# A change to a kernel

A Trainium2 kernel in Tile for eight cores. Each change is traced through the code before it is run; then its result is given, and at the end why.

## The inputs

From the reference program:

~~~python
D_MODEL = 2048
BATCH = 1
SEQ = 512
DEPTH = 1
DIFF_HEADS = 4
DIFF_QK_DIM = 64
DIFF_V_DIM = 2 * DIFF_QK_DIM
DIFF_WIDTH = DIFF_HEADS * DIFF_V_DIM
DIFF_QK_COLS = DIFF_HEADS * 2 * DIFF_QK_DIM
SWA_Q_HEADS = 8
SWA_KV_HEADS = 2
SWA_GROUP = SWA_Q_HEADS // SWA_KV_HEADS
SWA_HEAD_DIM = 64
SWA_WINDOW = 128
SWA_WIDTH = SWA_Q_HEADS * SWA_HEAD_DIM
SWA_KV_COLS = SWA_KV_HEADS * SWA_HEAD_DIM
RWKV_HEADS = 16
RWKV_HEAD_DIM = 64
RWKV_WIDTH = RWKV_HEADS * RWKV_HEAD_DIM
DECAY_LORA = 96
ICLR_LORA = 96
GATE_LORA = 256
RWKV_COLS = 3 * RWKV_WIDTH + DECAY_LORA + ICLR_LORA + GATE_LORA
MIX_WIDTH = DIFF_WIDTH + SWA_WIDTH + RWKV_WIDTH
IN_COLS = 2 * DIFF_QK_COLS + DIFF_WIDTH + SWA_WIDTH + 2 * SWA_KV_COLS + RWKV_COLS
FFN_HIDDEN = (8 * D_MODEL + 3 * 256 - 1) // (3 * 256) * 256
ALIBI_HEADS = DIFF_HEADS + SWA_Q_HEADS
Q_BLOCK = 128
NORM_EPS = 1e-5
RWKV_GN_EPS = 64e-5
NEG_INF = -1e30
kernel_name = 'hybrid_diffattn_swa_sink_rwkv7_swiglu'
~~~

The reference program's inputs, by name, type and shape, before any split over the cores:

~~~text
x: bfloat16 [1, 512, 2048]
attn_norm_g: bfloat16 [1, 2048]
w_in: bfloat16 [1, 2048, 5824]
diff_lambda: bfloat16 [1, 4, 64]
diff_subln_g: bfloat16 [1, 128]
swa_sinks: bfloat16 [1, 8]
rwkv_mu: bfloat16 [1, 3520]
rwkv_w0: bfloat16 [1, 1024]
rwkv_w2: bfloat16 [1, 96, 1024]
rwkv_a0: bfloat16 [1, 1024]
rwkv_a2: bfloat16 [1, 96, 1024]
rwkv_g2: bfloat16 [1, 256, 1024]
rwkv_k_k: bfloat16 [1, 1024]
rwkv_k_a: bfloat16 [1, 1024]
rwkv_r_k: bfloat16 [1, 16, 64]
rwkv_ln_w: bfloat16 [1, 1024]
rwkv_ln_b: bfloat16 [1, 1024]
w_out: bfloat16 [1, 2048, 2048]
ffn_norm_g: bfloat16 [1, 2048]
w_gate_up: bfloat16 [1, 2048, 11264]
w_down: bfloat16 [1, 5632, 2048]
final_norm_g: bfloat16 [2048]
~~~

## The kernel

This version passes the check below. Parts that the changes do not touch are left out, as marked.

~~~python
import collections
import contextlib
import functools
import ml_dtypes
import numpy as np
import concourse.bass as bass
from concourse import mybir
BF = mybir.dt.bfloat16
F32 = mybir.dt.float32
ALU = mybir.AluOpType
ACT = mybir.ActivationFunctionType
AX = mybir.AxisListType
GROUP = [list(range(8))]
C0 = float(np.exp(-0.5))
RW0 = 2304
SYNC = mybir.DependencyInfo(mybir.DependencyClass.Sync, mybir.DependencyReason.DATA)
def input_shard_spec():
# ... lines 18 to 27 left out
    for n in ("w2", "a2", "g2"):
        spec["rwkv_" + n] = (None, None, eight)
    return spec
def _constants():
    i = np.arange(128)
    j = np.arange(64)
# ... lines 34 to 36 left out
    ident = np.eye(128)
    parts = [
# ... lines 39 to 46 left out
        np.ones((128, 128)),
    ]
    pack = np.concatenate(parts, axis=1).astype(ml_dtypes.bfloat16)
    sel = np.zeros((128, 8, 128))
    for q in range(8):
        for p in range(16):
            sel[p::16, q, p * 8 + q] = 1.0
    sel = sel.reshape(128, 1024).astype(ml_dtypes.bfloat16)
    samep = ((i[:, None] // 8) == (i[None, :] // 8)).astype(np.float32)
    idx = np.arange(1, 13)
    m = 2.0 ** (-8.0 * idx / 12)
    di = np.arange(2, 12, 3)
    si = np.setdiff1d(np.arange(12), di)
    bias = np.zeros((8, 128, 2, 1024), np.float32)
    keys = np.concatenate([np.arange(256), np.arange(512)])[None, :]
    slot = (np.arange(768) >= 256)[None, :]
# ... lines 63 to 69 stand in the diff
                np.where((d2 >= 0) & (d2 < 128), -m[si[r]] * d2, -1e30),
            ],
            axis=1,
        ).astype(np.float32)
        hi = full.astype(ml_dtypes.bfloat16).astype(np.float32)
        bias[r, :, 0] = hi
        bias[r, :, 1] = np.where(full < -1e29, 0.0, full - hi)
    bias = bias.reshape(1024, 2048).astype(ml_dtypes.bfloat16)
    return pack, sel, samep, bias
def kernel(tc, ins, outs):
    nc = tc.nc
    pid = nc.partition_id()
    pack, selc, fpack, biasc = _constants()
    cpk = nc.inline_tensor(pack, name="cpk")
    csl = nc.inline_tensor(selc, name="csl")
    cfp = nc.inline_tensor(fpack, name="cfp")
    cbi = nc.inline_tensor(biasc, name="cbi")
    st = contextlib.ExitStack()
    v, s, g, te = nc.vector, nc.scalar, nc.gpsimd, nc.tensor
    x = ins["x"]
    w_in = ins["w_in"]
    W0 = st.enter_context(tc.sbuf_pool(name="W0", bufs=1, side="left"))
    PS = st.enter_context(tc.psum_pool(name="PS", bufs=1))
    NB = {"u": 3, "f": 2, "t": 1, "l": 2}
    def bank(dt=F32, shape=(128, 512), tag="u"):
        return PS.tile(list(shape), dt, name="bank" + tag, tag="bank" + tag, bufs=NB[tag])
    flip = [0]
    def evac(out, in_):
        flip[0] ^= 1
        if flip[0]:
            v.tensor_copy(out, in_)
        else:
            s.copy(out, in_)
    def after(dma, trig):
        tc.add_manual_dep(dma.ins, trig.ins.name, SYNC, reason="turn on the DMA engines")
# ... lines 105 to 108 left out
    same64 = cb[:, 128:256]
    id64 = cb[:, 256:320]
    up2 = cb[:, 320:448]
# ... lines 112 to 118 left out
    def flat(name, off=0, n=128):
        return ins[name][:].flatten()[bass.ds(off, n)].rearrange("(p a) -> p a", a=1)
    v.memset(pcm[:], 0.0)
    nc.scalar.dma_start(out=pcm[0:56, 3:4], in_=flat("rwkv_mu", pid * 56 + 3072, 56))
    for n in (1, 0, 2):
        nc.scalar.dma_start(out=pcm[:, n : n + 1], in_=flat("rwkv_mu", pid * 128 + 1024 * n))
    nc.scalar.dma_start(out=cb[:, 128:768], in_=cpk[:, 128:768])
    xts = []
    for tb in range(4):
        nc.sync.dma_start(out=wd[:, tb, :], in_=x[0, tb * 128 : (tb + 1) * 128, :])
        xts.append(wd[:, tb, :])
    stP1 = contextlib.ExitStack()
    P1 = stP1.enter_context(tc.sbuf_pool(name="P1", bufs=1, side="right"))
    stP2 = contextlib.ExitStack()
    heads = (slice(0, 64), slice(64, 128))
    mixd = w0t("mixd", [128, 8, 2, 128])
    mixs = w0t("mixs", [128, 4, 512])
    w_o = w0t("w_o", [128, 16, 256])
    xs = w0t("xs", [128, 4, 256])
    bias = w0t("bias", [128, 2, 1024])
    rsb = w0t("rsb", [128, 512], F32)
# ... lines 140 to 143 left out
    dc = w0t("dc", [128, 32], F32)
    pc = w0t("pc", [128, 32], F32)
    pcb = w0t("pcb", [128, 14])
    pcl = w0t("pcl", [128, 6])
    pcf = w0t("pcf", [128, 6], F32)
    mixr = w0t("mixr", [128, 8, 512], tag="wide")
    P2 = stP2.enter_context(tc.sbuf_pool(name="P2", bufs=1, side="left"))
    xT = [P1.tile([128, 4, 512], BF, name="xT%d" % i) for i in range(4)]
    def wtile(off, n):
        return w_in[0, :, bass.ds(off, n)].rearrange("(c p) n -> p c n", p=128)
    def wt(name):
        return P1.tile([128, 16, 128], BF, name=name)
    wsqk_t, wva_t, wdk_t, wdq_t = wt("wsqk_t"), wt("wva_t"), wt("wdk_t"), wt("wdq_t")
    wv_t, wr_t, wk_t, wl_t = wt("wv_t"), wt("wr_t"), wt("wk_t"), wt("wl_t")
    hd = pid // 2
    half = pid % 2
    kvh = pid // 4
    pc_late = [(4, "r_k"), (5, "ln_w"), (6, "ln_b")]
    for n, nm in ((2, "k_k"), (0, "w0"), (1, "a0"), (3, "k_a")):
        g.dma_start(out=pcb[:, 5 + n : 6 + n], in_=flat("rwkv_" + nm))
    v.memset(wl_t[:, :, 56:64], 0.0)
# ... lines 165 to 171 stand in the diff
    v.memset(dc[:, 19:20], -0.5)
    v.memset(dc[:, 20:28], -0.5)
    mhalf = dc[:, 19:20]
    mhalf8 = dc[:, 20:28]
    v.memset(onesf[:], 1.0)
    scanm = P2.tile([128, 512], BF, name="scanm")
    v.memset(scanm[:], 1.0)
    v.memset(scanm[:].rearrange("p (c t) -> p c t", t=64)[:, :, 0:1], 0.0)
    v.tensor_copy(identf, ident)
    pcA = w0t("pcA", [128, 16], F32)
    pst = bank(BF, (128, 1024))
    te.transpose(pst[:, 0:16], prowA[:], ident[0:16, 0:16])
    v.tensor_copy(pcA[:], pst[:, 0:16])
    def spread(out, col, n, m):
        ps = bank(tag="l")
        w = 128 // m
        for c in range(n):
            for j in range(m):
                te.matmul(ps[j * w : j * w + w, c * 128 : c * 128 + 128],
                          lhsT=col(c, j).to_broadcast([128, w]), rhs=identf, start=True, stop=True)
        if out is not None:
            v.tensor_copy(out, ps[:])
        return ps
    ss4 = w0t("ss4", [128, 4], F32)
    for tb in range(4):
        junk = P2.tile([128, 2048], BF, name="junk", tag="pT")
        for c4 in range(4):
            pt = bank(BF, (128, 4, 128), tag="u" if c4 % 2 else "f")
# ... lines 200 to 216 stand in the diff
    with tc.issue_after(powi.ins):
        for n, nm in pc_late:
            g.dma_start(out=pcl[:, 2 + n - 4 : 3 + n - 4], in_=flat("rwkv_" + nm))
        g.dma_start(out=pcl[:, 5:6], in_=flat("diff_subln_g"))
        for m in range(2):
            g.dma_start(out=pcl[:, m : m + 1], in_=flat("ffn_norm_g", m * 128))
    with tc.issue_after(lastmul.ins):
        v.tensor_copy(pc[:, 2:5], pcm[:, 0:3])
        v.tensor_copy(pc[:, 13:14], pcm[:, 3:4])
        v.tensor_scalar(dc[:, 0:3], pc[:, 2:5], -1.0, 1.0, op0=ALU.mult, op1=ALU.add)
        v.tensor_scalar(dc[:, 3:4], pc[:, 13:14], -1.0, 1.0, op0=ALU.mult, op1=ALU.add)
    ffn_g = [pcf[:, m : m + 1] for m in range(2)]
    mu = [pc[:, 2 + i : 3 + i] for i in range(3)] + [pc[:, 13:14]]
    kk_c, ka_c = pc[:, 7:8], pc[:, 8:9]
    rk_c, lnw_c, lnb_c, g08 = [pcf[:, 2 + i : 3 + i] for i in range(4)]
    om = [dc[:, i : i + 1] for i in range(4)]
    w0h, a0h = dc[:, 4:5], dc[:, 5:6]
    c2, c1 = dc[:, 6:7], dc[:, 7:8]
    queue = collections.deque()
    def fill(us):
        while queue and us > 0:
            cost, fn = queue.popleft()
            fn()
            us -= cost
    def proj_parts(w, done, parts=4, cost=1.05):
        state = {}
        def part(i):
            if i == 0:
                state["ps"] = bank(tag="f")
            n = 16 // parts
            for c in range(i * n, i * n + n):
                te.matmul(state["ps"][:], lhsT=w[:, c, :], rhs=xT[c // 4][:, c % 4, :], start=(c == 0), stop=(c == 15))
            if i == parts - 1:
                done(state["ps"])
        return [(cost, functools.partial(part, i)) for i in range(parts)]
    def run(parts):
        for _, fn in parts:
            fn()
    tms = [P2.tile([128, 513], F32, name="tm%d" % i) for i in range(2)]
# ... lines 256 to 287 stand in the diff
        trig = cc.last_trigger
        cc.wait_inc(cc.sems[0], inc, acquire=[lall])
    lora_dst = {}
    for nm, n in (("w2", 2), ("a2", 3), ("g2", 5)):
        lora_dst[nm] = P2.tile([56, n, 128], BF, name=nm + "p")
        g.memset(lora_dst[nm][:], 0.0)
    def lora_rows(nm, slot0, first, count):
        done = 0
        while done < count:
            j = first + done
            slot, p = j // 56, j % 56
            n = min(56 - p, count - done)
            nc.sync.dma_start(
                out=lora_dst[nm][p : p + n, slot - slot0, :], in_=ins["rwkv_" + nm][0, done : done + n, :]
            )
# ... lines 303 to 335 stand in the diff
        ps = bank()
# ... lines 337 to 410 stand in the diff
        stt = P2.tile([128, 8], F32, name="stt", bufs=8)
        if sink is None:
            v.tensor_reduce(stt[:, 1:2], ps[:, 0:w], axis=AX.X, op=ALU.max, negate=True)
        else:
            v.tensor_reduce(stt[:, 0:1], ps[:, 0:w], axis=AX.X, op=ALU.max)
# ... lines 416 to 442 stand in the diff
    def values():
        pt = bank(BF, (128, 8, 128), tag="t")
# ... lines 445 to 451 stand in the diff
    oss = P2.tile([128, 4], F32, name="oss")
    od = P2.tile([128, 2, 128], BF, name="od")
    def d_out(qb):
        r0, r1 = got["d", qb, 0][1], got["d", qb, 1][1]
        po = bank(tag="f")
        for c in range(2):
            for kb in range(NK[qb]):
                te.matmul(po[:, c * 128 : c * 128 + 128], lhsT=pT[:, kb, qb * 2 + c, :], rhs=vvd[:, kb, :],
                          start=(kb == 0), stop=(kb == NK[qb] - 1))
        v.tensor_mul(r1[:, 6:7], r1[:, 5:6], nlam)
# ... lines 462 to 473 stand in the diff
        s.activation(od[:], pt[:], ACT.Copy, scale=g08)
        with tc.collective(replica_groups=GROUP, shared_outs=[mixd[:]], sems=1, stream="attention") as cc:
            inc = cc.remote_dma_broadcast_einops(
                mixd[:].rearrange("p r a b -> p r (a b)"), od[:].rearrange("p a b -> p (a b)"), remote_sem=cc.sems[0],
                repeat="R p f -> S p R f",
            )
            cc.wait_inc(cc.sems[0], inc, acquire=[mixd[:]])
    qTs = P2.tile([64, 512], BF, name="qTs")
    kTs = P2.tile([64, 512], BF, name="kTs")
    def s_qk(ps):
        v.scalar_tensor_tensor(qTs[:], ps[0:64, :], 0.125, rsb[0:64, :], op0=ALU.mult, op1=ALU.mult)
        v.tensor_mul(kTs[:], ps[64:128, :], rsb[64:128, :])
    pTs = P2.tile([128, 2, 512], BF, name="pTs")
    osw = P2.tile([64, 512], BF, name="osw")
# ... lines 488 to 498 stand in the diff
            qs = slice(qb * 128, qb * 128 + 128)
            kbs = [0] if qb == 0 else [qb - 1, qb]
            for i, kb in enumerate(kbs):
                te.matmul(po[0:64, qs], lhsT=vvs[:, kb, :], rhs=pTs[:, i, qs], start=(i == 0), stop=(i == len(kbs) - 1))
        s.copy(osw[:], po[0:64, :])
        with tc.collective(replica_groups=GROUP, shared_outs=[mixs[:]], sems=1, stream="window") as cc:
            inc = cc.remote_dma_broadcast_einops(
# ... lines 506 to 545 stand in the diff
    def grid(fn, tag="u"):
        ps = bank(F32, (128, 8, 64), tag)
        for h in heads:
            for c in range(8):
                fn(ps, h, c)
        return ps
    def pair(l, r):
        return grid(
            lambda ps, h, c: te.matmul(
# ... lines 555 to 565 stand in the diff
    def tokens(src, dst):
        pt = bank(BF, (128, 8, 64))
# ... lines 568 to 574 stand in the diff
            ps = bank(F32, (128, 4, 128))
            for h in heads:
# ... lines 577 to 631 stand in the diff
    pN = grid(
        lambda ps, h, c: build(ps, h, c, [(Bn[h, c, :], GW[h, c, 64:128]), (Kn[h, c, :], Vn[h, c, :])]), tag="l"
    )
    MT = unit("MT")
    psM = grid(lambda ps, h, c: te.matmul(ps[h, c, :], lhsT=GW[h, c, 0:64], rhs=Bn[h, c, :], start=True, stop=True))
    v.tensor_add(MT[:], psM[:], bc8(id64))
    psH = grid(lambda ps, h, c: te.matmul(ps[h, c, :], lhsT=GW[h, c, 0:64], rhs=MB[h, c, :], start=True, stop=True))
    HT = unit("HT")
    v.tensor_add(HT[:], psH[:], c64(ar[:, 1, :]))
# ... lines 641 to 675 stand in the diff
            )
    def finish_mix(c0, n):
        pt = bank(BF, (128, 4, 64))
        for i in range(n):
            for h in heads:
                te.transpose(pt[h, i, :], yn[h, c0 + i, :], ident[h, h])
        t = slice(c0 * 64, (c0 + n) * 64)
        v.scalar_tensor_tensor(
            bon[:, t], pt[:, 0:n, :].rearrange("p a b -> p (a b)"), lnw_c, bon[:, t], op0=ALU.mult, op1=ALU.add
        )
        v.tensor_mul(ymix[:, t], bon[:, t], gT[:, t])
    S = None
    for c in range(8):
        if c < 7 and c:
            for h in heads:
                te.matmul(pN[h, c, :], lhsT=MT[h, c, :], rhs=S[h, :], start=False, stop=True, skip_group_check=True)
        if c:
            for h in heads:
                te.matmul(psY[h, c, :], lhsT=HT[h, c, :], rhs=S[h, :], start=False, stop=True, skip_group_check=True)
        if c < 7:
            S = P2.tile([128, 64], BF, name="S%d" % c)
            s.activation(S[:], pN[:, c, :], ACT.Copy, scale=Ep[:, c, 64:65])
# ... lines 698 to 708 stand in the diff
        cc.wait_inc(cc.sems[0], inc, acquire=[mixr[:]])
    fill(1000)
    stP1.close()
    stM.close()
    wo = ins["w_out"]
    after(nc.sync.dma_start(out=w_o[:, 0:4, :], in_=wo[0, 0:512, :].rearrange("(c p) n -> p c n", p=128)), trig)
    for R in range(8):
        after(
            nc.sync.dma_start(
                out=w_o[R * 16 : (R + 1) * 16, 4:8, :],
                in_=wo[0, 512 + R * 64 : 512 + (R + 1) * 64, :].rearrange("(k p) n -> p k n", p=16),
            ),
            trig,
        )
    after(nc.sync.dma_start(out=w_o[:, 8:16, :], in_=wo[0, 1024:2048, :].rearrange("(c p) n -> p c n", p=128)), trig)
    after(
        nc.sync.dma_start(out=xs[:], in_=x[0, :, bass.ds(pid * 256, 256)].rearrange("(t p) n -> p t n", p=128)), trig
    )
    g.memset(wd[64:128, 5, :], 0.0)
    after(nc.sync.dma_start(out=wd[:, 0:5, :], in_=ins["w_down"][0, 0:640, :].rearrange("(c p) n -> p c n", p=128)), trig)
    after(nc.sync.dma_start(out=wd[0:64, 5, :], in_=ins["w_down"][0, 640:704, :]), trig)
    W3 = st.enter_context(tc.sbuf_pool(name="W3", bufs=1, side="right", reuse_waits="tile"))
    wgu = ins["w_gate_up"]
    after(nc.sync.dma_start(out=samep, in_=cfp[:, :]), trig)
    wg4 = [W3.tile([128, 4, 1408], BF, name="wg%d" % i) for i in range(4)]
    for i in (3, 2, 1, 0):
        src = wgu[0, i * 512 : (i + 1) * 512, :].rearrange("(c p) n -> p c n", p=128)
# ... lines 736 to 742 stand in the diff
        mc = slice(m * 128, m * 128 + 128)
        for tb in range(4):
# ... lines 745 to 756 stand in the diff
    P3 = st.enter_context(tc.sbuf_pool(name="P3", bufs=1, side="left", reuse_waits="tile"))
    x2s = [P3.tile([128, 512], BF, name="x2s%d" % m) for m in range(2)]
    hxs = [P3.tile([128, 512], BF, name="hxs%d" % m) for m in range(2)]
    hx = [P3.tile([128, 8, 512], BF, name="hx%d" % m) for m in range(2)]
    sqs = [P3.tile([128, 512], BF, name="sqs%d" % m) for m in range(2)]
    ssm = P3.tile([1, 512], F32, name="ssm")
    ssa = P3.tile([8, 512], F32, name="ssa")
    for m in range(2):
        mc = slice(m * 128, m * 128 + 128)
        for c in range(8, 16):
            te.matmul(pso[m][:], lhsT=w_o[:, c, mc], rhs=srcs[c], start=False, stop=(c == 15), skip_group_check=True)
        s.activation(hxs[m][:], pso[m][:], ACT.Copy, scale=ffn_g[m])
        v.tensor_copy(x2s[m][:], pso[m][:])
        s.activation(sqs[m][:], pso[m][:], ACT.Square)
    pq = bank()
    for m in range(2):
        te.matmul(pq[0:1, :], lhsT=ones[:, 0:1], rhs=sqs[m][:], start=(m == 0), stop=(m == 1))
    v.tensor_copy(ssm[:], pq[0:1, :])
    with tc.collective(replica_groups=GROUP, shared_outs=[hx[0][:], hx[1][:], ssa[:]], sems=3) as cc:
        incs = []
        for m in range(2):
            incs.append(
                cc.remote_dma_broadcast_einops(hx[m][:], hxs[m][:], remote_sem=cc.sems[m], repeat="R p f -> S p R f")
            )
        incs.append(cc.remote_dma_broadcast_einops(ssa[:], ssm[:], remote_sem=cc.sems[2], repeat="R p f -> S (R p) f"))
# ... lines 782 to 784 left out
        trig = cc.last_trigger
    x2n = P3.tile([128, 4, 2, 128], BF, name="x2n")
    for m in range(2):
        pt = bank(BF, (128, 4, 128))
        for tb in range(4):
            te.transpose(pt[:, tb, :], x2s[m][:, tb * 128 : tb * 128 + 128], ident)
        evac(x2n[:, :, m, :], pt[:])
    rst = P3.tile([128, 512], F32, name="rst")
    rsx = P3.tile([128, 8], F32, name="rsx")
    def ffn_rstd():
        pr = bank(tag="t")
        for c in range(4):
            te.matmul(pr[:, c : c + 1], lhsT=ssa[:, c * 128 : c * 128 + 128], rhs=onesf[:], start=True, stop=True)
        v.tensor_scalar(rsx[:, 0:4], pr[:, 0:4], 1.0 / 2048, 1e-5, op0=ALU.mult, op1=ALU.add)
        g.tensor_tensor(rsx[:, 4:8], rsx[:, 0:4], mhalf8[:, 0:4], op=ALU.pow)
        spread(rst[:], lambda c, j: rsx[:, 4 + c : 5 + c], 4, 1)
    sel = P3.tile([128, 1024], BF, name="sel")
    after(nc.sync.dma_start(out=sel[:], in_=csl[:, :]), trig)
# ... lines 803 to 819 left out
    order = [(m, R) for m in range(2) for R in range(8)]
    rot = [0]
    def gate(off):
        ps = bank(tag="uuuffl"[rot[0] % 6])
# ... lines 824 to 838 left out
    ps = gate(640)
# ... lines 840 to 844 left out
    def down(tb):
# ... lines 846 to 853 left out
        inc = cc.remote_dma_broadcast_einops(
            rcv[tb][:], D[tb][:], remote_sem=cc.sems[tb], rearrange="R (S p) f -> S (R p) f"
        )
        cc.wait_inc(cc.sems[tb], inc, acquire=[rcv[tb][:]])
    def finish(tb):
        ps = bank(tag="f")
# ... lines 860 to 865 left out
        pt = bank(tag="f")
# ... lines 867 to 871 left out
        inc = cc.remote_dma_broadcast_einops(fin[tb][:], fo[:], remote_sem=cc.sems[4 + tb], repeat="R p f -> S p R f")
        cc.wait_inc(cc.sems[4 + tb], inc, acquire=[fin[tb][:]])
# ... lines 874 to 887 left out
~~~

## The check

Each version is built for the chip and then run in the instruction-level simulator with its race detector on. The run must end, and the outputs must be finite and agree with the reference within bounds. A version can fail by a data race, a semaphore race, a deadlock, NaN or inf, wrong values, a read of memory that it has not written, or a refusal by the build. The simulator fills memory that was never written with NaN and refuses most reads of bytes that still belong to an earlier tile. Tile gives a tile its slot at its first write; tiles of one tag take their slots in the order in which the code first writes them, while other ready work may be reordered; a deadlock over slots is found when the kernel is built. The race detector takes semaphore waits and drains, with what follows from them, as order. Queue order serves between TensorE's matmuls and transposes, except in the row-tile case below; on another engine it does not order a compute instruction's write after an earlier compute instruction's read, whatever the distance. It also counts as data races, when nothing orders them, two engines on one PSUM bank and 32-partition quadrant, reads included; two matmuls from different row tiles of one tiling mode into one bank and quadrant; and two Pool instructions in which different Q7 cores both read or both write the same 16 partitions, the cores being counted from each operand's start partition. A wait on an engine's compute instruction covers its earlier compute instructions. Most reads of SBUF or PSUM bytes last written under another tensor's name are refused, padding included.

## Change 1, to the kernel above

~~~diff
--- before.py
+++ after.py
@@ -63,7 +63,7 @@
     d2 = i[:, None] + 128.0 - np.arange(256)[None, :]
     for r in range(8):
         h = r % 2
-        d1 = i[:, None] + np.where(slot, 384 - 128 * h, 128 * h) - keys
+        d1 = i[:, None] + 128 * h + 256 * slot - keys
         full = np.concatenate(
             [
                 np.where(d1 >= 0, -m[di[r // 2]] * d1, -1e30),
@@ -165,7 +165,6 @@
     nc.sync.dma_start(out=wl_t[:, :, 0:56], in_=wtile(RW0 + 3072 + pid * 56, 56))
     nc.sync.dma_start(out=wl_t[:, :, 64:128], in_=wtile(2176 + kvh * 64, 64))
     nc.sync.dma_start(out=wk_t[:], in_=wtile(RW0 + 1024 + pid * 128, 128))
-    nc.sync.dma_start(out=wv_t[:], in_=wtile(RW0 + 2048 + pid * 128, 128))
     nc.sync.dma_start(out=wr_t[:], in_=wtile(RW0 + pid * 128, 128))
     snk = w0t("snk", [128, 1])
     lam4 = w0t("lam4", [128, 256])
@@ -200,17 +199,10 @@
             for ci in range(4):
                 c = c4 * 4 + ci
                 te.transpose(pt[:, ci, :], xts[tb][:, c * 128 : (c + 1) * 128], ident)
-            if c4 == 3 and tb % 2 == 0:
-                for ci in range(4):
-                    s.activation(
-                        xT[c4][:, ci, tb * 128 : (tb + 1) * 128], pt[:, ci, :], ACT.Copy,
-                        scale=pcA[:, c4 * 4 + ci : c4 * 4 + ci + 1],
-                    )
-            else:
-                v.tensor_mul(
-                    xT[c4][:, :, tb * 128 : (tb + 1) * 128], pt[:],
-                    pcA[:, c4 * 4 : c4 * 4 + 4].unsqueeze(2).to_broadcast([128, 4, 128]),
-                )
+            v.tensor_mul(
+                xT[c4][:, :, tb * 128 : (tb + 1) * 128], pt[:],
+                pcA[:, c4 * 4 : c4 * 4 + 4].unsqueeze(2).to_broadcast([128, 4, 128]),
+            )
         s.activation(junk[:], xts[tb], ACT.Square, accum_out=ss4[:, tb : tb + 1])
     lastmul = v.tensor_scalar(ss4[:], ss4[:], 1.0 / 2048, 1e-5, op0=ALU.mult, op1=ALU.add)
     powi = g.tensor_tensor(rs4[:], ss4[:], mhalf8[:, 0:4], op=ALU.pow)
@@ -256,32 +248,36 @@
     for t in tms:
         g.memset(t[:, 0:1], 0.0)
     turn = [0]
-    def shift(ps, m, i, out):
+    def shift1(ps, m, i):
         tm = tms[turn[0] % 2]
         turn[0] += 1
         v.tensor_mul(tm[0:m, 1:513], ps[0:m, :], rsb[0:m, :])
         o = P2.tile([128, 512], F32, name="tmo", bufs=2)
         s.activation(o[0:m, :], tm[0:m, 1:513], ACT.Copy, scale=om[i][0:m, :])
+        return tm, o, m, i
+    def shift2(parts, out):
+        tm, o, m, i = parts
         return v.scalar_tensor_tensor(out[0:m, :], tm[0:m, 0:512], mu[i][0:m, :], o[0:m, :], op0=ALU.mult, op1=ALU.add)
     def t512(name, dt=BF, tag=None):
         return P2.tile([128, 512], dt, name=name, tag=tag or name)
+    EN = mybir.EngineType
     stM = contextlib.ExitStack()
-    stM.enter_context(tc.manual_schedule(engines={mybir.EngineType.PE}))
+    stM.enter_context(tc.manual_schedule(engines={EN.PE, EN.DVE, EN.Activation}))
     got = {}
-    run(proj_parts(wl_t, lambda ps: got.update(l=ps)))
-    kT = t512("kT")
-    kparts = proj_parts(wk_t, lambda ps: shift(ps, 128, 1, kT))
-    run(kparts[:1])
+    def keep(name):
+        return lambda ps: got.__setitem__(name, ps)
+    lparts = proj_parts(wl_t, keep("l"))
+    run(lparts[:3])
     spread(rsb[:], lambda c, j: rs4[:, c : c + 1], 4, 1)
+    run(lparts[3:])
     lmine = P2.tile([56, 512], BF, name="lmine")
-    lmi = shift(got["l"], 56, 3, lmine)
-    with tc.issue_after(lmi.ins):
-        v.tensor_copy(pc[:, 5:9], pcb[:, 5:9])
-        v.tensor_scalar(dc[:, 4:6], pc[:, 5:7], 0.5, None, op0=ALU.mult)
-        v.tensor_scalar(dc[:, 6:7], pc[:, 8:9], 0.5, None, op0=ALU.mult)
-        v.tensor_scalar(dc[:, 7:8], pc[:, 8:9], -0.5, 1.0, op0=ALU.mult, op1=ALU.add)
+    shift2(shift1(got["l"], 56, 3), lmine)
     vbT = t512("vbT")
     v.tensor_mul(vbT[64:128, :], got["l"][64:128, :], rsb[64:128, :])
+    v.tensor_copy(pc[:, 5:9], pcb[:, 5:9])
+    v.tensor_scalar(dc[:, 4:6], pc[:, 5:7], 0.5, None, op0=ALU.mult)
+    v.tensor_scalar(dc[:, 6:7], pc[:, 8:9], 0.5, None, op0=ALU.mult)
+    v.tensor_scalar(dc[:, 7:8], pc[:, 8:9], -0.5, 1.0, op0=ALU.mult, op1=ALU.add)
     lall = w0t("lall", [128, 8, 512], tag="wide")[0:56]
     with tc.collective(replica_groups=GROUP, shared_outs=[lall], sems=1) as cc:
         inc = cc.remote_dma_broadcast_einops(lall, lmine[:], remote_sem=cc.sems[0], repeat="R p f -> S p R f")
@@ -303,33 +299,26 @@
             done += n
     lora_rows("w2", 0, 0, 96)
     lora_rows("a2", 1, 96, 96)
+    after(nc.sync.dma_start(out=wv_t[:], in_=wtile(RW0 + 2048 + pid * 128, 128)), trig)
     after(nc.sync.dma_start(out=wdk_t[:], in_=wtile(512 + hd * 128, 128)), trig)
     after(nc.sync.dma_start(out=wdq_t[:], in_=wtile(hd * 128, 128)), trig)
-    nc.sync.dma_start(out=bias[:], in_=cbi[bass.ds(pid * 128, 128), :].rearrange("p (a b) -> p a b", a=2))
-    for o, off, n in (
-        (wva_t[:], 1024 + hd * 128, 128),
-        (wsqk_t[:, :, 0:64], 1536 + pid * 64, 64),
-        (wsqk_t[:, :, 64:128], 2048 + kvh * 64, 64),
-    ):
-        nc.sync.dma_start(out=o, in_=wtile(off, n))
+    nc.sync.dma_start(out=wva_t[:], in_=wtile(1024 + hd * 128, 128))
     lora_rows("g2", 3, 192, 256)
-    w2p, a2p, g2p = lora_dst["w2"], lora_dst["a2"], lora_dst["g2"]
     nc.sync.dma_start(out=snk[:], in_=ins["swa_sinks"][:, :].to_broadcast([128, 1]))
     nc.sync.dma_start(
         out=lam4[:], in_=ins["diff_lambda"][:].flatten().rearrange("(a b) -> a b", a=1).to_broadcast([128, 256])
     )
-    run(kparts[1:])
+    nc.sync.dma_start(out=wsqk_t[:, :, 0:64], in_=wtile(1536 + pid * 64, 64))
+    nc.sync.dma_start(out=wsqk_t[:, :, 64:128], in_=wtile(2048 + kvh * 64, 64))
+    nc.sync.dma_start(out=bias[:], in_=cbi[bass.ds(pid * 128, 128), :].rearrange("p (a b) -> p a b", a=2))
+    w2p, a2p, g2p = lora_dst["w2"], lora_dst["a2"], lora_dst["g2"]
+    run(proj_parts(wk_t, keep("k")))
+    kT = t512("kT")
+    shift2(shift1(got["k"], 128, 1), kT)
     ksq = t512("ksq")
     s.activation(ksq[:], kT[:], ACT.Square, scale=kk_c)
-    vT = t512("vT")
-    run(proj_parts(wv_t, lambda ps: shift(ps, 128, 2, vT)))
-    pss = bank()
-    for c in range(4):
-        te.matmul(pss[:, c * 2 : c * 2 + 2], lhsT=ksq[:, c * 128 : c * 128 + 128],
-                  rhs=same64.rearrange("p (h n) -> p h n", h=2)[:, :, 0], start=True, stop=True)
-    kss = P2.tile([128, 16], F32, name="kss")
-    v.tensor_scalar(kss[:, 0:8], pss[:, 0:8], 1e-24, None, op0=ALU.max)
-    g.tensor_tensor(kss[:, 8:16], kss[:, 0:8], mhalf8, op=ALU.pow)
+    rparts = proj_parts(wr_t, keep("r"))
+    run(rparts[:2])
     tw = P2.tile([56, 2, 512], BF, name="tw")
     s.activation(tw[:], lall[:, 0:2, :], ACT.Tanh)
     def lora(wp, src, n, s0):
@@ -337,74 +326,66 @@
         for i in range(n):
             te.matmul(ps[:], lhsT=wp[:, i, :], rhs=src[:, s0 + i, :], start=(i == 0), stop=(i == n - 1))
         return ps
-    rT = t512("rT")
-    rparts = proj_parts(wr_t, lambda ps: shift(ps, 128, 0, rT))
-    run(rparts[:1])
+    pss = bank()
+    for c in range(4):
+        te.matmul(pss[:, c * 2 : c * 2 + 2], lhsT=ksq[:, c * 128 : c * 128 + 128],
+                  rhs=same64.rearrange("p (h n) -> p h n", h=2)[:, :, 0], start=True, stop=True)
+    psw = lora(w2p, tw, 2, 0)
     psa = lora(a2p, lall, 3, 1)
-    psw = lora(w2p, tw, 2, 0)
+    kss = P2.tile([128, 16], F32, name="kss")
+    v.tensor_scalar(kss[:, 0:8], pss[:, 0:8], 1e-24, None, op0=ALU.max)
+    g.tensor_tensor(kss[:, 8:16], kss[:, 0:8], mhalf8, op=ALU.pow)
     thw = t512("thw")
     s.activation(thw[:], psw[:], ACT.Tanh, bias=w0h, scale=0.5)
     tha = t512("tha")
     s.activation(tha[:], psa[:], ACT.Tanh, bias=a0h, scale=0.5)
-    rn = spread(None, lambda c, j: kss[:, 8 + 2 * c + j : 9 + 2 * c + j], 4, 2)
-    kkn = t512("kkn")
-    v.scalar_tensor_tensor(kkn[:], kT[:], kk_c, rn[:], op0=ALU.mult, op1=ALU.mult)
-    run(rparts[1:])
+    ah = t512("ah")
+    s.activation(ah[:], tha[:], ACT.Copy, scale=0.5, bias=0.5)
     sig = t512("sig", F32)
     v.tensor_scalar(sig[:], thw[:], 0.5, 0.5, op0=ALU.mult, op1=ALU.add)
     cs = t512("cs", F32)
     v.tensor_tensor_scan(cs[:], scanm[:], sig[:], 0.0, op0=ALU.mult, op1=ALU.add)
+    run(rparts[2:3])
+    rn = spread(None, lambda c, j: kss[:, 8 + 2 * c + j : 9 + 2 * c + j], 4, 2)
+    run(rparts[3:])
     Ep = P2.tile([128, 8, 65], F32, name="Ep")
     g.memset(Ep[:, :, 0:1], 1.0)
     E3 = t512("E3", F32)
     c64 = lambda ap: ap.rearrange("p (c t) -> p c t", t=64)
     s.activation(Ep[:, :, 1:65], c64(cs[:]), ACT.Exp, scale=-C0)
-    expi = s.activation(E3[:], cs[:], ACT.Exp, scale=C0)
-    ah = t512("ah")
-    s.activation(ah[:], tha[:], ACT.Copy, scale=0.5, bias=0.5)
+    s.activation(E3[:], cs[:], ACT.Exp, scale=C0)
+    kkn = t512("kkn")
+    v.scalar_tensor_tensor(kkn[:], kT[:], kk_c, rn[:], op0=ALU.mult, op1=ALU.mult)
     b2 = t512("b2")
     g.tensor_mul(b2[:], ah[:], kkn[:])
+    ar = P2.tile([128, 2, 512], BF, name="ar")
+    v.scalar_tensor_tensor(c64(ar[:, 0, :]), c64(kkn[:]), -1.0, Ep[:, :, 0:64], op0=ALU.mult, op1=ALU.mult)
+    bh, kh = t512("bh"), t512("kh")
     km = t512("km")
     s.activation(km[:], tha[:], ACT.Identity, scale=c2, bias=c1)
     g.tensor_mul(km[:], km[:], kT[:])
-    ar = P2.tile([128, 2, 512], BF, name="ar")
-    v.scalar_tensor_tensor(c64(ar[:, 0, :]), c64(kkn[:]), -1.0, Ep[:, :, 0:64], op0=ALU.mult, op1=ALU.mult)
-    bh, kh = t512("bh"), t512("kh")
+    rsh = shift1(got["r"], 128, 0)
     v.tensor_mul(bh[:], b2[:], E3[:])
-    v.tensor_mul(c64(ar[:, 1, :]), c64(rT[:]), Ep[:, :, 1:65])
-    khi = v.tensor_mul(kh[:], km[:], E3[:])
-    with tc.issue_after(khi.ins):
-        v.tensor_copy(pcf[:, 0:5], pcl[:, 0:5])
-        v.tensor_scalar(pcf[:, 5:6], pcl[:, 5:6], 0.8, None, op0=ALU.mult)
-        v.tensor_copy(dc[:, 9:10], snk[:])
-        lprod = P2.tile([128, 2, 64], F32, name="lprod")
-        l4 = lam4[:].rearrange("p (a b n) -> p a b n", a=2, b=2)
-        v.tensor_mul(lprod[:], l4[:, :, 0, :], l4[:, :, 1, :])
-        v.tensor_reduce(dc[:, 10:12], lprod[:], axis=AX.X, op=ALU.add)
-    with tc.issue_after(expi.ins):
-        s.activation(dc[:, 12:14], dc[:, 10:12], ACT.Exp)
-    v.tensor_sub(dc[:, 14:15], dc[:, 13:14], dc[:, 12:13])
-    v.tensor_scalar(dc[:, 15:16], dc[:, 14:15], -0.2, None, op0=ALU.add)
-    snkf, nlam = dc[:, 9:10], dc[:, 15:16]
+    vparts = proj_parts(wv_t, keep("v"))
+    run(vparts[:2])
     kTd = t512("kTd")
     qT = P2.tile([128, 2, 128], BF, name="qT")
-    qoff = (half * 128, 384 - half * 128)
+    mine2 = lambda ap: ap.rearrange("p (j h t) -> p j h t", j=2, h=2)[:, :, bass.ds(half, 1), :]
+    def q_done(ps):
+        v.scalar_tensor_tensor(
+            qT[:].unsqueeze(2), ps[:, 0:256].rearrange("p (j h t) -> p j h t", j=2, h=1), 0.125, mine2(rsb[:]),
+            op0=ALU.mult, op1=ALU.mult,
+        )
     def q_part(i):
         if i == 0:
             got["q"] = bank(tag="f")
         for c in range(i * 8, i * 8 + 8):
-            for j in range(2):
-                te.matmul(got["q"][:, j * 128 : j * 128 + 128], lhsT=wdq_t[:, c, :],
-                          rhs=xT[c // 4][:, c % 4, bass.ds(qoff[j], 128)], start=(c == 0 and j == 0), stop=(c == 15),
-                          skip_group_check=True)
+            te.matmul(got["q"][:, 0:256].rearrange("p (j h t) -> p j h t", j=2, h=1), lhsT=wdq_t[:, c, :],
+                      rhs=mine2(xT[c // 4][:, c % 4, :]), start=(c == 0), stop=(c == 15))
         if i == 1:
-            for j in range(2):
-                v.scalar_tensor_tensor(
-                    qT[:, j, :], got["q"][:, j * 128 : j * 128 + 128], 0.125, rsb[:, bass.ds(qoff[j], 128)],
-                    op0=ALU.mult, op1=ALU.mult,
-                )
-    def scores(lhs, rhs, w, b0, sink, tag):
-        ps = bank(tag=tag)
+            q_done(got["q"])
+    def scores(lhs, rhs, w, b0, sink):
+        ps = bank(tag="f")
         te.matmul(ps[:, 0:w], lhsT=lhs, rhs=rhs, start=True, stop=False)
         for i in range(2):
             te.matmul(ps[:, 0:w], lhsT=ident, rhs=bias[:, i, b0 : b0 + w], start=False, stop=(i == 1))
@@ -416,27 +397,31 @@
             v.tensor_scalar(stt[:, 1:2], stt[:, 0:1], sink, -1.0, op0=ALU.max, op1=ALU.mult)
         pe = P2.tile([128, 512], BF, name="pe", bufs=4)
         s.activation(pe[:, 0:w], ps[:, 0:w], ACT.Exp, bias=stt[:, 1:2], accum_out=stt[:, 2:3])
+        if sink is not None:
+            s.activation(stt[:, 3:4], sink, ACT.Exp, bias=stt[:, 1:2])
+        return pe, stt, w, sink
+    def settle(entry):
+        pe, stt, w, sink = entry
         den = stt[:, 2:3]
         if sink is not None:
-            s.activation(stt[:, 3:4], sink, ACT.Exp, bias=stt[:, 1:2])
             v.tensor_add(stt[:, 4:5], stt[:, 2:3], stt[:, 3:4])
             den = stt[:, 4:5]
         v.reciprocal(stt[:, 5:6], den)
         if sink is not None:
             v.tensor_scalar(pe[:, 0:w], pe[:, 0:w], stt[:, 5:6], None, op0=ALU.mult)
-        return pe, stt
-    def turned(pe, nk, dst):
+    def turned(pe, nk, dst, eng):
         pt = bank(BF, (128, 8, 128), tag="t")
         for i in range(nk):
             te.transpose(pt[:, i, :], pe[:, i * 128 : i * 128 + 128], ident)
-        evac(dst, pt[:, 0:nk, :])
+        eng(dst, pt[:, 0:nk, :])
     pT = P2.tile([128, 4, 4, 128], BF, name="pT")
     NK = (2, 4)
     def d_scores(qb, c):
         w = NK[qb] * 128
-        got["d", qb, c] = scores(qT[heads[c], qb, :], kTd[heads[c], 0:w], w, 256 * qb, None, "f")
+        got["d", qb, c] = scores(qT[heads[c], qb, :], kTd[heads[c], 0:w], w, 256 * qb, None)
     def d_turn(qb, c):
-        turned(got["d", qb, c][0], NK[qb], pT[:, 0 : NK[qb], qb * 2 + c, :])
+        settle(got["d", qb, c])
+        turned(got["d", qb, c][0], NK[qb], pT[:, 0 : NK[qb], qb * 2 + c, :], v.tensor_copy)
     vaT = t512("vaT")
     vvd = P2.tile([128, 4, 128], BF, name="vvd")
     vvs = P2.tile([128, 4, 64], BF, name="vvs")
@@ -445,7 +430,7 @@
         for tb in range(4):
             te.transpose(pt[:, tb, :], vaT[:, tb * 128 : tb * 128 + 128], ident)
             te.transpose(pt[:, 4 + tb, 0:64], vbT[64:128, tb * 128 : tb * 128 + 128], ident[64:128, 64:128])
-        s.copy(vvd[:], pt[:, 0:4, :])
+        v.tensor_copy(vvd[:], pt[:, 0:4, :])
         s.copy(vvs[:], pt[:, 4:8, 0:64])
     odn = P2.tile([128, 2, 128], F32, name="odn")
     ods = P2.tile([128, 2, 128], BF, name="ods")
@@ -462,12 +447,12 @@
         v.tensor_scalar(odn[:, qb, :], po[:, 0:128], r0[:, 5:6], None, op0=ALU.mult)
         v.scalar_tensor_tensor(odn[:, qb, :], po[:, 128:256], r1[:, 6:7], odn[:, qb, :], op0=ALU.mult, op1=ALU.add)
         s.activation(ods[:, qb, :], odn[:, qb, :], ACT.Square, accum_out=oss[:, qb : qb + 1])
-        if qb:
-            v.tensor_scalar(oss[:, 0:2], oss[:, 0:2], 1.0 / 128, 1e-5, op0=ALU.mult, op1=ALU.add)
-            g.tensor_tensor(oss[:, 2:4], oss[:, 0:2], mhalf8[:, 0:2], op=ALU.pow)
-            for j in range(2):
-                v.tensor_scalar(ods[:, j, :], odn[:, j, :], oss[:, 2 + j : 3 + j], None, op0=ALU.mult)
+    def d_norm():
+        v.tensor_scalar(oss[:, 0:2], oss[:, 0:2], 1.0 / 128, 1e-5, op0=ALU.mult, op1=ALU.add)
+        g.tensor_tensor(oss[:, 2:4], oss[:, 0:2], mhalf8[:, 0:2], op=ALU.pow)
     def d_send():
+        for j in range(2):
+            v.tensor_scalar(ods[:, j, :], odn[:, j, :], oss[:, 2 + j : 3 + j], None, op0=ALU.mult)
         pt = bank(BF, (128, 2, 128), tag="t")
         for qb in range(2):
             te.transpose(pt[:, qb, :], ods[:, qb, :], ident)
@@ -488,11 +473,12 @@
     def s_scores(qb):
         k0, nk, j0 = (0, 1, 128) if qb == 0 else (qb - 1, 2, 0)
         got["s", qb] = scores(
-            qTs[:, qb * 128 : qb * 128 + 128], kTs[:, k0 * 128 : (k0 + nk) * 128], nk * 128, 768 + j0, snkf, "f"
+            qTs[:, qb * 128 : qb * 128 + 128], kTs[:, k0 * 128 : (k0 + nk) * 128], nk * 128, 768 + j0, snkf
         )
     def s_turn(qb):
         nk = 1 if qb == 0 else 2
-        turned(got["s", qb][0], nk, pTs[:, 0:nk, qb * 128 : qb * 128 + 128])
+        settle(got["s", qb])
+        turned(got["s", qb][0], nk, pTs[:, 0:nk, qb * 128 : qb * 128 + 128], v.tensor_copy)
     def s_out():
         po = bank(tag="f")
         for qb in range(4):
@@ -506,40 +492,6 @@
                 mixs[:], osw[:], remote_sem=cc.sems[0], repeat="R (k p) f -> S (R p) k f", sizes={"k": 4}
             )
             cc.wait_inc(cc.sems[0], inc, acquire=[mixs[:]])
-    def add(cost, fn, *args):
-        queue.append((cost, functools.partial(fn, *args)))
-    queue.extend(proj_parts(wdk_t, lambda ps: v.tensor_mul(kTd[:], ps[:], rsb[:])))
-    for i in range(2):
-        add(1.05, q_part, i)
-    va_parts = proj_parts(wva_t, lambda ps: v.tensor_mul(vaT[:], ps[:], rsb[:]))
-    order = [(1, 0), (1, 1), (0, 0), (0, 1)]
-    queue.append(va_parts[0])
-    for i in range(2):
-        add(0.8, d_scores, *order[i])
-    queue.extend(va_parts[1:3])
-    for i in range(2):
-        add(0.4, d_turn, *order[i])
-    queue.append(va_parts[3])
-    for i in range(2, 4):
-        add(0.5, d_scores, *order[i])
-    sq_parts = proj_parts(wsqk_t, s_qk)
-    queue.extend(sq_parts[0:2])
-    add(0.6, values)
-    for i in range(2, 4):
-        add(0.3, d_turn, *order[i])
-    queue.extend(sq_parts[2:4])
-    add(0.5, d_out, 0)
-    add(0.8, d_out, 1)
-    add(0.5, s_scores, 0)
-    add(0.5, s_scores, 1)
-    add(0.4, s_turn, 0)
-    add(0.3, d_send)
-    add(0.5, s_scores, 2)
-    add(0.4, s_turn, 1)
-    add(0.5, s_scores, 3)
-    add(0.4, s_turn, 2)
-    add(0.4, s_turn, 3)
-    add(0.6, s_out)
     bc8 = lambda ap: ap.unsqueeze(1).to_broadcast([128, 8, 64])
     def unit(name, n=64, tag=None):
         return P2.tile([128, 8, n], BF, name=name, tag=tag or name, bufs=8 if tag else 1)
@@ -555,11 +507,11 @@
                 ps[h, c, :], lhsT=l[h, c * 64 : c * 64 + 64], rhs=r[h, c * 64 : c * 64 + 64], start=True, stop=True
             )
         )
-    def step(name, l, r, add_=None):
+    def step(name, l, r, add_=None, eng=None):
         out = unit(name, tag="ut")
         ps = grid(lambda ps, h, c: te.matmul(ps[h, c, :], lhsT=l[h, c, :], rhs=r[h, c, :], start=True, stop=True))
         if add_ is None:
-            s.copy(out[:], ps[:])
+            (eng or s.copy)(out[:], ps[:])
         else:
             v.tensor_add(out[:], ps[:], add_[:])
         return out
@@ -568,7 +520,7 @@
         for h in heads:
             for c in range(8):
                 te.transpose(pt[h, c, :], src[h, c * 64 : c * 64 + 64], ident[h, h])
-        evac(dst, pt[:])
+        s.copy(dst, pt[:])
     def apply(name, l, r, add_):
         out = unit(name, 128)
         for c0 in (0, 4):
@@ -577,55 +529,73 @@
                 for c in range(4):
                     te.matmul(ps[h, c, :], lhsT=l[h, c0 + c, :], rhs=r[h, c0 + c, :], start=True, stop=True)
             if add_ is None:
-                evac(out[:, c0 : c0 + 4, :], ps[:])
+                (s.copy if c0 else v.tensor_copy)(out[:, c0 : c0 + 4, :], ps[:])
             else:
                 v.tensor_add(out[:, c0 : c0 + 4, :], ps[:], add_[:, c0 : c0 + 4, :])
         return out
-    FILL = 1.1
+    kd = proj_parts(wdk_t, lambda ps: v.tensor_mul(kTd[:], ps[:], rsb[:]))
+    va = proj_parts(wva_t, lambda ps: v.tensor_mul(vaT[:], ps[:], rsb[:]))
+    sq = proj_parts(wsqk_t, s_qk, 8, 0.52)
     RHS = unit("RHS", 128)
     Vn, Bn, Kn = unit("Vn"), unit("Bn"), unit("Kn")
     Ad, Nn, Ld, IL = unit("Ad", tag="ut"), unit("Nn"), unit("Ld", tag="ut"), unit("IL", tag="ut")
-    tokens(vT[:], Vn[:])
+    MB, MK, MA = unit("MB"), unit("MK"), unit("MA")
     psL = pair(bh[:], ar[:, 0, :])
     v.tensor_mul(Ld[:], psL[:], bc8(up16))
     psA = pair(ar[:, 0, :], bh[:])
     v.tensor_mul(Ad[:], psA[:], bc8(lo16))
     v.tensor_add(IL[:], Ld[:], bc8(id64))
     v.tensor_mul(Nn[:], psA[:], bc8(lon))
-    fill(1.5 * FILL)
+    rT = t512("rT")
+    shift2(rsh, rT)
+    run(vparts[2:])
     A2 = step("A2", Ld, Ad)
     L2 = step("L2", Ad, Ld)
-    MB, MK, MA = unit("MB"), unit("MK"), unit("MA")
-    fill(FILL)
+    v.tensor_mul(kh[:], km[:], E3[:])
+    vsh = shift1(got["v"], 128, 2)
+    vT = t512("vT")
+    run(kd[:1])
     A4 = step("A4", L2, A2)
     Q1 = step("Q1", A2, IL, IL)
     L4 = step("L4", A2, L2)
-    psm = pair(bh[:], ar[:, 1, :])
-    v.tensor_mul(MB[:], psm[:], bc8(up2[:, 64:128]))
-    fill(FILL)
+    v.tensor_mul(c64(ar[:, 1, :]), c64(rT[:]), Ep[:, :, 1:65])
+    shift2(vsh, vT)
+    run(kd[1:2])
+    psMA = pair(kh[:], ar[:, 0, :])
     A8 = step("A8", L4, A4)
     Q2 = step("Q2", A4, Q1, Q1)
-    psm = pair(kh[:], ar[:, 0, :])
-    v.tensor_mul(MA[:], psm[:], bc8(up2[:, 0:64]))
-    fill(FILL)
+    v.tensor_mul(MA[:], psMA[:], bc8(up2[:, 0:64]))
+    tokens(vT[:], Vn[:])
+    run(kd[2:3])
     DT = step("DT", A8, Q2, Q2)
     tokens(ar[:, 0, :], RHS[:, :, 0:64])
     psx = grid(lambda ps, h, c: te.matmul(ps[h, c, :], lhsT=MA[h, c, :], rhs=Vn[h, c, :], start=True, stop=True))
-    evac(RHS[:, :, 64:128], psx[:])
-    fill(FILL)
+    s.copy(RHS[:, :, 64:128], psx[:])
+    run(kd[3:])
     BT = step("BT", Nn, DT)
+    R1 = apply("R1", DT, RHS, None)
     Bm = step("Bm", DT, Nn)
-    R1 = apply("R1", DT, RHS, None)
+    q_part(0)
+    q_part(1)
+    R2 = apply("R2", BT, R1, R1)
+    B2T = step("B2T", Bm, BT)
     tokens(bh[:], Bn[:])
-    fill(FILL)
-    B2T = step("B2T", Bm, BT)
-    R2 = apply("R2", BT, R1, R1)
+    psMB = pair(bh[:], ar[:, 1, :])
+    v.tensor_mul(MB[:], psMB[:], bc8(up2[:, 64:128]))
+    run(va[:1])
+    GW = apply("GW", B2T, R2, R2)
     tokens(kh[:], Kn[:])
-    psm = pair(kh[:], ar[:, 1, :])
-    v.tensor_mul(MK[:], psm[:], bc8(up2[:, 64:128]))
-    fill(FILL)
-    GW = apply("GW", B2T, R2, R2)
-    fill(FILL)
+    psMK = pair(kh[:], ar[:, 1, :])
+    v.tensor_mul(MK[:], psMK[:], bc8(up2[:, 64:128]))
+    run(va[1:2])
+    sg = P2.tile([56, 5, 512], BF, name="sg")
+    gsum = P2.tile([128, 1], F32, name="gsum")
+    gT = t512("gT")
+    rk = t512("rk")
+    rksel = P2.tile([128, 128], BF, name="rksel")
+    bon = t512("bon")
+    s.activation(sg[:], lall[:, 3:8, :], ACT.Tanh, scale=0.5)
+    g.tensor_mul(rk[:], rT[:], km[:])
     def build(ps, h, c, pairs):
         for i, (l, r) in enumerate(pairs):
             te.matmul(ps[h, c, :], lhsT=l, rhs=r, start=(c == 0 and i == 0), stop=False, skip_group_check=True)
@@ -641,35 +611,72 @@
     psY = grid(
         lambda ps, h, c: build(ps, h, c, [(MB[h, c, :], GW[h, c, 64:128]), (MK[h, c, :], Vn[h, c, :])]), tag="l"
     )
-    sg = P2.tile([56, 5, 512], BF, name="sg")
-    with tc.issue_after(expi.ins):
-        s.activation(sg[:], lall[:, 3:8, :], ACT.Tanh, scale=0.5)
-    gsum = P2.tile([128, 1], F32, name="gsum")
-    gT = t512("gT")
-    rk = t512("rk")
-    g.tensor_mul(rk[:], rT[:], km[:])
-    rksel = P2.tile([128, 128], BF, name="rksel")
+    v.tensor_copy(pcf[:, 0:5], pcl[:, 0:5])
+    v.tensor_scalar(pcf[:, 5:6], pcl[:, 5:6], 0.8, None, op0=ALU.mult)
+    v.tensor_copy(dc[:, 9:10], snk[:])
+    lprod = P2.tile([128, 2, 64], F32, name="lprod")
+    l4 = lam4[:].rearrange("p (a b n) -> p a b n", a=2, b=2)
+    v.tensor_mul(lprod[:], l4[:, :, 0, :], l4[:, :, 1, :])
+    v.tensor_reduce(dc[:, 10:12], lprod[:], axis=AX.X, op=ALU.add)
     v.tensor_scalar(rksel[:], same64, rk_c, None, op0=ALU.mult)
-    bon = t512("bon")
-    def gate_bonus():
+    snkf, nlam = dc[:, 9:10], dc[:, 15:16]
+    def lam():
+        s.activation(dc[:, 12:14], dc[:, 10:12], ACT.Exp)
+        v.tensor_sub(dc[:, 14:15], dc[:, 13:14], dc[:, 12:13])
+        v.tensor_scalar(dc[:, 15:16], dc[:, 14:15], -0.2, None, op0=ALU.add)
+    def gate_out():
         psg = bank()
         for i in range(5):
             te.matmul(psg[:, 0:1], lhsT=g2p[:, i, :], rhs=ones[0:56, 0:1], start=(i == 0), stop=(i == 4))
         v.tensor_scalar(gsum[:], psg[:, 0:1], 0.5, None, op0=ALU.mult)
         s.activation(gT[:], lora(g2p, sg, 5, 0)[:], ACT.Identity, scale=0.5, bias=gsum[:])
+        lam()
+    def bonus():
         psb = bank()
         te.matmul(psb[:], lhsT=rksel[:], rhs=rk[:], start=True, stop=True)
         v.tensor_mul(bon[:], psb[:], vT[:])
         v.tensor_scalar(bon[:], bon[:], lnb_c, None, op0=ALU.add)
-    queue.insert(2, (1.8, gate_bonus))
+    def add(cost, fn, *args):
+        queue.append((cost, functools.partial(fn, *args)))
+    queue.append(va[2])
+    add(0.3, bonus)
+    queue.append(va[3])
+    add(1.4, gate_out)
+    add(0.8, d_scores, 1, 0)
+    add(0.8, d_scores, 1, 1)
+    queue.extend(sq[0:2])
+    add(0.4, d_turn, 1, 0)
+    queue.extend(sq[2:4])
+    add(0.4, d_turn, 1, 1)
+    add(0.5, d_scores, 0, 0)
+    add(0.5, d_scores, 0, 1)
+    queue.extend(sq[4:6])
+    add(0.3, d_turn, 0, 0)
+    queue.extend(sq[6:8])
+    add(0.3, d_turn, 0, 1)
+    add(0.6, values)
+    add(0.5, s_scores, 0)
+    add(0.5, s_scores, 1)
+    add(0.5, d_out, 0)
+    add(0.7, d_out, 1)
+    add(0.4, s_turn, 0)
+    add(0.0, d_norm)
+    add(0.5, s_scores, 2)
+    add(0.4, s_turn, 1)
+    add(0.5, s_scores, 3)
+    add(0.3, d_send)
+    add(0.4, s_turn, 2)
+    add(0.4, s_turn, 3)
+    add(0.6, s_out)
     ymix = t512("ymix")
     yn = unit("yn")
     bst = P2.tile([128, 8, 6], F32, name="bst")
     bag = P2.tile([128, 8, 2], F32, name="bag")
     brs = P2.tile([128, 8], F32, name="brs")
-    def norm(c0, n):
+    def norm1(c0, n):
         v.tensor_scalar(brs[:, c0 : c0 + n], bag[:, c0 : c0 + n, 1], 64e-5, None, op0=ALU.add)
         g.tensor_tensor(brs[:, c0 : c0 + n], brs[:, c0 : c0 + n], mhalf8[:, 0:n], op=ALU.pow)
+    def norm2(c0, n):
         for c in range(c0, c0 + n):
             v.tensor_scalar(
                 yn[:, c, :], psY[:, c, :], bag[:, c, 0:1], brs[:, c : c + 1], op0=ALU.subtract, op1=ALU.mult
@@ -698,11 +705,17 @@
         v.bn_stats(bst[:, c, :], psY[:, c, :])
         v.bn_aggr(bag[:, c, :], bst[:, c, :])
         if c == 3:
-            norm(0, 4)
-        fill(0.55)
-    finish_mix(0, 4)
-    norm(4, 4)
-    fill(1.5)
+            norm1(0, 4)
+        if c == 4:
+            norm2(0, 4)
+        if c == 6:
+            finish_mix(0, 4)
+        if c < 7:
+            fill(0.8)
+    norm1(4, 4)
+    fill(0.5)
+    norm2(4, 4)
+    fill(0.8)
     finish_mix(4, 4)
     with tc.collective(replica_groups=GROUP, shared_outs=[mixr[:]], sems=1) as cc:
         inc = cc.remote_dma_broadcast_einops(mixr[:], ymix[:], remote_sem=cc.sems[0], repeat="R p f -> S p R f")
@@ -736,7 +749,7 @@
         nc.sync.dma_start(out=wg4[i][:, :, 0:704], in_=src[:, :, bass.ds(pid * 704, 704)])
         nc.sync.dma_start(out=wg4[i][:, :, 704:768], in_=src[:, :, bass.ds(5632 + 640 + pid * 704, 64)])
         nc.sync.dma_start(out=wg4[i][:, :, 768:1408], in_=src[:, :, bass.ds(5632 + pid * 704, 640)])
-    md = mixd[:].rearrange("p (h a) b t -> p h a b t", a=2)
+    md = mixd[:].rearrange("p (h a) b t -> p h b a t", a=2)
     srcs = [None] * 4 + [mixs[:, i, :] for i in range(4)] + [mixr[:, i, :] for i in range(8)]
     pso = [bank(tag="l") for _ in range(2)]
     for m in range(2):
@@ -745,12 +758,8 @@
             te.matmul(pso[m][:, tb * 128 : tb * 128 + 128], lhsT=xs[:, tb, mc], rhs=ident, start=(tb == 0), stop=False,
                       skip_group_check=True)
         for c in range(4):
-            for o, r in (
-                (slice(0, 256), md[:, c, :, 0, :]),
-                (slice(256, 384), md[:, c, 1, 1, :]),
-                (slice(384, 512), md[:, c, 0, 1, :]),
-            ):
-                te.matmul(pso[m][:, o], lhsT=w_o[:, c, mc], rhs=r, start=False, stop=False, skip_group_check=True)
+            te.matmul(pso[m][:].rearrange("p (j a t) -> p j a t", j=2, a=2), lhsT=w_o[:, c, mc], rhs=md[:, c, :, :, :],
+                      start=False, stop=False, skip_group_check=True)
         for c in range(4, 8):
             te.matmul(pso[m][:], lhsT=w_o[:, c, mc], rhs=srcs[c], start=False, stop=False, skip_group_check=True)
     stP2.close()
~~~

### Trace

1. Diff in order.
 - `d1`: differential query blocks become h and 2+h.
 - `wv_t`: DMA moves behind `trig`. Its neighbours are re-ordered.
 - `xT` build: one DVE multiply for every `c4`. Banks "u" and "f".
 - `shift` splits into `shift1`/`shift2`. Manual order now covers PE, DVE and ACT.
 - l, k, r, v projections: held in bank "f" through `keep`. `tms` and `tmo` have two slots each.
 - lora/kss/kkn order changes. Banks "u" and "l".
 - `q_part`: one strided matmul per c. `q_done` reads `rsb` through `mine2`.
 - `scores`/`settle`/`turned` split. `pe` has 4 slots, `stt` 8, bank "t" 1.
 - `d_norm` is separated from `d_send`.
 - Solve chain ("ut", 8 slots) re-interleaved. `gate_bonus` splits in two. The queue is rebuilt.
 - `norm1`/`norm2`; `finish_mix(0, 4)` moves to c == 6.
 - `md` is permuted. One matmul replaces three.

2. Is the token assignment consistent? `d1 = i + 128*h + 256*slot - keys` gives query position 128h+i for slot 0 (keys 0..255) and 256+128h+i for slot 1 (keys 0..511). `mine2` views 512 columns as (j=2, h=2, t=128) and takes `bass.ds(half, 1)`, so column = 256j + 128·half + t. With half = pid % 2 and h = r % 2 these are the same positions. The slot 0 maximum is 255, within 256 keys. `d_scores` uses `b0 = 256 * qb`: qb 0 takes columns 0..255 and qb 1 takes 256..767, matching `keys`.

3. Does the output side put blocks back? `mixd` is [128, 8, 2, 128], source r = 2·head + half. `"p (h a) b t -> p h b a t"` followed by `md[:, c, :, :, :]` gives (b, a, t) with steps 128, 256, 1. The output view `(j a t)` has steps 256, 128, 1, so block b of half a lands at 256b + 128a, the position of step 2. 2·2·128 = 512 fp32 columns, exactly one bank. Only the tb == 0 matmul has start=True, and all later matmuls in that bank have start=False, so no bits are cleared midway.

4. Are the new q operands legal? Output `got["q"][:, 0:256]` viewed (2, 1, 128) equals the rhs shape [128, 2, 1, 128]. There are three free dims, and the partition stays in dim 0, as the Trainium skill's SBUF page requires. start at c == 0 only, stop at c == 15, one group in its bank. The DVE operands are `qT[:].unsqueeze(2)`, the PSUM view and `mine2(rsb[:])`, all [128, 2, 1, 128]. Only one input is in PSUM, which the PSUM page permits.

5. With three engines in program order, can a "f" slot (2) be awaited before its release stands in the program?
 - l: last read is `vbT`, before k is allocated. k: last read is `shift1`, before r.
 - r: allocated by `rparts[:2]`, last read by `rsh`, before `vparts[:2]` allocates v.
 - kd: allocated by `run(kd[:1])`, after `vsh` read v. q: allocated after kd[3] emitted the `kTd` multiply.
 - va: allocated after `q_done`. Its parts 2 and 3 are queued ahead of every `d_scores`.
 - sq: stays open across d_turn and d(0,0), d(0,1); those two share the other slot, each being read by its own reduce and exp before the next allocation.
 No allocation needs a later reader.

6. Same question for "u" (3) and "t" (1). The "u" tiles are first written in the order psL, psA, A2, L2, A4, Q1, L4, psMA, A8, Q2, then `tokens(vT)`. That last one needs one of the banks of psMA, A8 and Q2 released; at worst it waits for the Q2 add, which on DVE stands before the MA multiply. The Q2 add needs only the Q2 matmuls, and these precede the tokens transposes on PE. No cycle. Bank "t" is drained inside each `turned`, `values` and `d_send` call.

7. "ut": 14 tiles on 8 slots, first writes Ld, Ad, IL, A2, L2, A4, Q1, L4, A8, Q2, DT, BT, Bm, B2T. For A8, Ld is free by then: its readers are IL, A2 and L2, all earlier. For Q2, Ad is (A2, L2). For DT, IL is (Q1). For BT, A2 is (A4, Q1, L4). For Bm, L2 is (A4, L4). For B2T, A4 is (A8, Q2). Every release is earlier.

8. `pe` (4): s0 needs d(1,0)'s transposes, s1 d(1,1)'s, s2 d(0,0)'s, s3 d(0,1)'s; all four d_turns are queued before `s_scores, 0`. `stt`: 4 + 4 = 8 tiles for 8 slots. `tmo` (2): l, k, r, v. r reuses l's slot after `shift2` for l; v reuses k's. `tms` alternate 0, 1, 0, 1; `shift2(rsh, rT)` reads tms[0] before anything else could rewrite it.

9. Could `finish_mix(0, 4)` at c == 6 read `gT` or `bon` before they are written? Fills of 0.8: c=0 runs va[2] (1.05). c=1 runs bonus (0.3) and then va[3]. c=2 runs gate_out (1.4). c=3 and c=4 run d_scores (0.8 each). c=5 runs sq[0], sq[1]. `bon` exists from c=1 and `gT` from c=2. `yn` 0..3 comes from `norm2(0, 4)` at c=4, with `brs` from `norm1` at c=3 and `bag` from c=0..3.

10. Are the small columns written before use? `pc[:, 5:9]` and `dc[:, 4:8]` are written right after `vbT`, before `kk_c`, `w0h`, `a0h`, `c2` and `c1` are read. `pcf[:, 0:6]` precedes `rksel`, `lnb_c`, `lnw_c`, `g08`. `dc[:, 10:12]` precedes `lam()`, which runs in gate_out at c=2; `nlam` is first read in d_out, after the loop. `snkf` is filled from `snk` by DVE before the queue runs. `r0[:, 5:6]` comes from `settle` in d_turn, before both d_outs.

11. PSUM collisions: `values` has `v.tensor_copy(vvd…)` and `s.copy(vvs…)` reading one bank. Tile serialises same-bank pairs of two engines within a tensor, so this is ordered. `apply` gives its DVE copy and its ACT copy separate banks. `bn_stats` on psY against the next PE write is the same tensor and is likewise ordered.

12. `wide` is shared by `lall` and `mixr`. `lall` readers are tw, the a2 lora and the `sg` Tanh, all emitted before the mixr collective. The mixr exchange now stands before the attention and window sends, but those have their own streams, and each send stands ahead of its own wait. The engine on which `wait_inc` and the ready signals run is not printed. Even in strict program order each core opens its mixr collective and issues its send before the `wait_inc` for its peers' sends, so no cross-core cycle shows.

13. Names: removed `lmi`, `expi`, `khi`, `FILL`, `norm`, `qoff` have no remaining use in the printed lines. `scores` is called with five arguments in both places, `turned` with four. `got` entries are 4-tuples and `[1]` is still `stt`. `mhalf8[:, 0:n]` and `pcA` are written earlier. The `pT` tag is shared with `junk` at 4096 bytes per partition each, and the junk writes come before.

14. Weighing: no fault found. The likeliest failures would be a slot cycle under the widened manual order, or an unprinted rule on the 4-D views. The riskiest new access is the early `finish_mix(0, 4)` reading `gT`, closed by `add(1.4, gate_out)` being popped at c=2. The block remapping agrees in bias, query and output views. The forecast is a pass.

Verdict before the run: it passes the check (chance of passing: 83 in 100).

### Result

The version passed the check.

## Why change 1 passed

A near version read memory that it had not written, or went out of bounds:

~~~text
concourse.bass_interp.WorkerFailure: Worker process crashed during simulation: 1 (exit code 1), 2 (exit code 1), 3 (exit code 1), 4 (exit code 1), 5 (exit code 1), 6 (exit code 1), 7 (exit code 1), 8 (exit code 1)
Worker 1 raised RuntimeError: Attempt to read data for sbuf tensor bon_1018 (id: 121) accessed memory that's uninitialized
(The other workers' errors are in this exception's `raised`, and on stderr.)
~~~

From that version to this one:

~~~diff
--- before.py
+++ after.py
@@ -639,7 +639,9 @@
     def add(cost, fn, *args):
         queue.append((cost, functools.partial(fn, *args)))
-    queue.extend(va[2:])
+    queue.append(va[2])
+    add(0.3, bonus)
+    queue.append(va[3])
+    add(1.4, gate_out)
     add(0.8, d_scores, 1, 0)
-    add(1.4, gate_out)
     add(0.8, d_scores, 1, 1)
     queue.extend(sq[0:2])
@@ -648,5 +650,4 @@
     add(0.4, d_turn, 1, 1)
     add(0.5, d_scores, 0, 0)
-    add(0.3, bonus)
     add(0.5, d_scores, 0, 1)
     queue.extend(sq[4:6])
~~~

The easiest place to break was when `bon` is first written. `finish_mix(0, 4)` now stands at `c == 6`, ahead of that trip's `fill(0.8)`, and reads `bon[:, t]` and `gT[:, t]`. `bonus` and `gate_out` write these only when `fill` pops them, and `fill` goes on only while `us > 0`.

In this version trip 0 pops `va[2]`, trip 1 `bonus` and `va[3]`, and trip 2 `gate_out`. Both tiles are written by then. `add(0.3, bonus)` directly after `queue.append(va[2])` keeps it right.

In the near version the pops are:
- trips 0 and 1: `va[2]`, then `va[3]`
- trip 2: `d_scores` (1, 0), where 0.8 - 0.8 leaves nothing
- trip 3: `gate_out`
- trip 4: `d_scores` (1, 1)
- trip 5: `sq[0]` and `sq[1]`

`bonus` stood behind `d_scores, 0, 0`, so `finish_mix(0, 4)` came first. That fits the message, "sbuf tensor bon_1018 ... uninitialized". `gT` was ready there, so moving `bonus` is what cured it. The deciding rule comes from the code (the pop rule of `fill` and the order of calls) and from the check, which fails a read of memory that the version has not written. Tile takes dependences from the accesses traced so far, so a read written before its producer has nothing to wait for.

On a chip. No chip run of this version is shown, and a pass in the simulator leaves that open.

The trace in hindsight. The forecast was right. Step 9 decided it: it ran the fills trip by trip, and its costs recount correctly, with `bonus` at c=1, `gate_out` at c=2 and `finish_mix(0, 4)` at c=6. One line of step 1 is wrong: `d_norm` was not separated from `d_send`. The diff takes its two lines out of the `if qb:` block of `d_out`, and moves that block's scaling loop into `d_send`. The verdict does not turn on it. Step 14 gave `gT` and `add(1.4, gate_out)` as the closing pair, but the near run failed on `bon`, which step 9 had also closed. Step 12 left open the engine on which `wait_inc` runs and treated it as a wait in program order. By default it executes nothing and holds no engine; this core's later reads and writes of the buffers in `acquire=` wait for the count. The pass settles, for the check, the slot-cycle and 4-D view doubts in step 14.

To carry over. When a consumer is moved to a fixed trip of a loop that pops its producers from a cost-driven queue, run the pops with their real costs, and check that every tile the consumer reads has been written by a pop before that trip.
